# A change to a kernel

A Trainium2 kernel in Tile. Each change is traced through the code before it is run; then its result is given, and at the end why.

## The inputs

From the reference program:

~~~python
D_MODEL = 1024
BATCH = 1
SEQ = 2048
DEPTH = 1
ATTN_HEADS = 4
QK_DIM = 64
V_DIM = 2 * QK_DIM
ATTN_WIDTH = ATTN_HEADS * V_DIM
ROPE_DIM = QK_DIM // 4
ROPE_THETA = 500000.0
Q_BLOCK = 128
HYENA_WIDTH = D_MODEL // 2
HYENA_ORDER = 2
FILTER_BANDS = 16
FILTER_EMB = 2 * FILTER_BANDS + 1
FILTER_HIDDEN = 64
DECAY_TARGET = 1e-2
FAST_DECAY_PCT = 0.3
SLOW_DECAY_PCT = 1.5
Q_COLS = ATTN_HEADS * 2 * QK_DIM
K_COLS = ATTN_HEADS * 2 * QK_DIM
V_COLS = ATTN_WIDTH
HY_COLS = (HYENA_ORDER + 1) * HYENA_WIDTH
GATE_COLS = 2 * D_MODEL
IN_COLS = Q_COLS + K_COLS + V_COLS + HY_COLS + GATE_COLS
N_EXPERTS = 16
CAPACITY_FACTOR = 2
EXPERT_HIDDEN = 1024
EPS = 1e-6
kernel_name = "hybrid_diffattn_hyena_ecmoe_block"
~~~

The reference program's inputs, by name, type and shape:

~~~text
x: float32 [1, 2048, 1024]
norm1_g: float32 [1, 1024]
w_in: float32 [1, 1024, 5120]
short_conv_w: float32 [1, 3, 1536]
short_conv_b: float32 [1, 1536]
q_norm_g: float32 [1, 64]
k_norm_g: float32 [1, 64]
lambda_q1: float32 [1, 64]
lambda_k1: float32 [1, 64]
lambda_q2: float32 [1, 64]
lambda_k2: float32 [1, 64]
subln_g: float32 [1, 128]
filt_w1: float32 [1, 33, 64]
filt_b1: float32 [1, 64]
filt_w2: float32 [1, 64, 64]
filt_b2: float32 [1, 64]
filt_w3: float32 [1, 64, 64]
filt_b3: float32 [1, 64]
filt_w_out: float32 [1, 64, 2048]
filt_freq: float32 [1, 64]
hyena_skip: float32 [1, 2, 512]
w_branch_attn: float32 [1, 512, 1024]
w_branch_hyena: float32 [1, 512, 1024]
w_out: float32 [1, 1024, 1024]
norm2_g: float32 [1, 1024]
w_router: float32 [1, 1024, 16]
w_gate: float32 [1, 16, 1024, 1024]
w_up: float32 [1, 16, 1024, 1024]
w_down: float32 [1, 16, 1024, 1024]
~~~

## The kernel

This version passes the check below. Parts that the changes do not touch are left out, as marked.

~~~python
import math
from contextlib import ExitStack
import numpy as np
import concourse.bass as bass
import concourse.tile as tile
from concourse import mybir
F32 = mybir.dt.float32
F32R = mybir.dt.float32r
BF16 = mybir.dt.bfloat16
I32 = mybir.dt.int32
AF = mybir.ActivationFunctionType
ALU = mybir.AluOpType
AX = mybir.AxisListType
PSUM = bass.MemoryType.PSUM
D = 1024
L = 2048
NT = L // 128
KD = D // 128
EPS = 1e-6
NH = 4
DK = 64
CW = 512
NE = 16
CAP = 256
FH = 1024
def dap(ap, off, dims):
    return bass.AP(tensor=ap.tensor, offset=ap.offset + off, ap=dims)
# ... lines 28 to 42 stand in the diff
class Env:
    pass
def constants(E, pool):
    nc = E.nc
    E.jp = jp = pool.tile([128, 128], I32, name="jp")
    nc.gpsimd.iota(jp, pattern=[[1, 128]], base=0, channel_multiplier=-1)
    E.idf = pool.tile([128, 128], F32, name="idf")
    nc.vector.tensor_scalar(E.idf, jp, 0.0, None, ALU.is_equal)
def rsqrt(nc, dst, tmp, src):
    nc.scalar.activation(dst, src, AF.Sqrt)
    nc.vector.reciprocal(dst, dst)
    nc.vector.tensor_tensor(tmp, dst, dst, ALU.mult)
    nc.vector.tensor_tensor(tmp, tmp, src, ALU.mult)
    nc.vector.tensor_scalar(tmp, tmp, -0.5, 1.5, ALU.mult, ALU.add)
    nc.vector.tensor_tensor(dst, dst, tmp, ALU.mult)
# ... lines 58 to 64 stand in the diff
        pw = ctx.enter_context(pool_of(tc, name="pj_w", bufs=9))
        pr = ctx.enter_context(pool_of(tc, name="pj_raw", bufs=3))
        pc = ctx.enter_context(pool_of(tc, name="pj_c", bufs=1))
        ps = ctx.enter_context(pool_of(tc, name="pj_ps", bufs=4, space=PSUM))
        po = ctx.enter_context(pool_of(tc, name="pj_o", bufs=3))
        g1 = pc.tile([128, KD], F32, name="g1")
        nc.sync.dma_start(g1, dap(norm1_g, 0, [[1, 128], [128, KD]]))
        sm = pc.tile([128, 3, NT], F32, name="sm")
        uT = []
        def turn(tg, px, pt):
            xs = []
            for j in range(4):
                t = tg * 4 + j
# ... lines 78 to 83 left out
                xs.append(xt)
            uh = pu.tile([128, KD, 512], F32R, name=f"uh{tg}")
            ul = pu.tile([128, KD, 512], F32R, name=f"ul{tg}")
            for k in range(KD):
# ... lines 88 to 90 left out
                nc.scalar.activation(uh[:, k], p, AF.Copy, scale=g1[:, k:k + 1])
                nc.vector.scalar_tensor_tensor(ul[:, k], p, g1[:, k:k + 1], uh[:, k].bitcast(F32),
                                               ALU.mult, ALU.subtract)
            uT.append((uh, ul))
        def weights(c):
            w = []
            for k in range(KD):
                r = pr.tile([128, 512], F32, name="r")
                E.last_load = nc.sync.dma_start(r, w_in[0, k * 128:(k + 1) * 128, c * 512:(c + 1) * 512])
                wh = pw.tile([128, 512], F32R, name="wh")
                wl = pw.tile([128, 512], F32R, name="wl")
                split(nc, wh, wl, r)
                w.append((wh, wl))
            return w
        def token_major(w, t):
            p = ps.tile([128, 512], F32, name="p")
            uh, ul = uT[t // 4]
            j = (t % 4) * 128
            for k in range(KD):
                mm3(nc, p, (uh[:, k, j:j + 128], ul[:, k, j:j + 128]), w[k], k == 0, k == KD - 1)
            return p
        def turned(c, w, t, pq):
            p = token_major(w, t)
            s = po.tile([128, 8, DK], F32, name="s")
            b = pq.tile([128, 8, DK], F32, name="b")
            n = pq.tile([128, 24], F32, name="n")
            p3 = p.rearrange("p (g d) -> p g d", d=DK)
            nc.scalar.activation(b, p3, AF.Square)
            nc.vector.tensor_reduce(n[:, :8], b, AX.X, ALU.add)
            rsqrt_mean(nc, n[:, 8:16], n[:, 16:], n[:, :8], DK)
            nc.vector.tensor_tensor(s, p3, n[:, 8:16, None].to_broadcast([128, 8, DK]), ALU.mult)
            nc.vector.tensor_tensor(s, s, gq[:, c:c + 1, :].to_broadcast([128, 8, DK]), ALU.mult)
# ... lines 123 to 127 left out
            nc.vector.tensor_tensor(s[:, :, :16], b[:, :, :16], b[:, :, 16:32], ALU.add)
            nc.sync.dma_start((qn, kn)[c][t * 128:(t + 1) * 128, :], s.rearrange("p g d -> p (g d)"))
        with pool_of(tc, name="pj_q", bufs=2) as pq:
            with pool_of(tc, name="pj_x", bufs=4) as px, pool_of(tc, name="pj_pt", bufs=3, space=PSUM) as pt:
                turn(0, px, pt)
                w = weights(0)
                gq = pc.tile([128, 2, DK], F32, name="gq")
                nc.sync.dma_start(gq[:, 0], dap(qg, 0, [[0, 128], [1, DK]]))
                nc.sync.dma_start(gq[:, 1], dap(kg, 0, [[0, 128], [1, DK]]))
                rp = pc.tile([128, NT, 2, 16], F32, name="rp")
                nc.sync.dma_start(rp, dap(rope, 0, [[32, 128], [128 * 32, NT], [16, 2], [1, 16]]))
                cw = pc.tile([128, 12, 4], F32, name="cw")
                for j in range(3):
                    nc.sync.dma_start(cw[:, :, j], dap(conv_w, j * 1536, [[1, 128], [128, 12]]))
                nc.sync.dma_start(cw[:, :, 3], dap(conv_b, 0, [[1, 128], [128, 12]]))
                for tg in range(4):
                    for t in range(tg * 4, tg * 4 + 4):
                        turned(0, w, t, pq)
                    if tg < 3:
                        turn(tg + 1, px, pt)
            side = mlp()
            w = weights(1)
            for t in range(NT):
                turned(1, w, t, pq)
                next(side, None)
            for _ in side:
                pass
        w = weights(2)
        last = E.last_load.ins
        for t in range(NT):
            p = token_major(w, t)
            s = po.tile([128, 512], F32, name="s")
            nc.vector.tensor_copy(s, p)
            nc.sync.dma_start(vs[t * 128:(t + 1) * 128, :], s)
            with tc.issue_after(last):
                for a in range(2):
                    nc.sync.dma_start(ud[t, :, a], uT[t // 4][a][:, :, (t % 4) * 128:(t % 4 + 1) * 128].bitcast(F32))
        pz = ctx.enter_context(pool_of(tc, name="pj_z", bufs=1))
        side, done = gen(), 0
        for c in range(3):
            w = weights(3 + c)
            for b in range(4):
                i = c * 4 + b
                z = pz.tile([128, L + 2], F32, name="z")
                nc.vector.memset(z[:, 0:1], 0.0)
                nc.vector.memset(z[:, L + 1:L + 2], 0.0)
                for tg in range(4):
                    p = ps.tile([128, 512], F32, name="p")
                    for k in range(KD):
                        mm3(nc, p, (w[k][0][:, b * 128:(b + 1) * 128], w[k][1][:, b * 128:(b + 1) * 128]),
                            (uT[tg][0][:, k], uT[tg][1][:, k]), k == 0, k == KD - 1)
                    nc.scalar.activation(z[:, 1 + tg * 512:513 + tg * 512], p, AF.Copy)
                    while done * 46 < 64 * (i * 4 + tg):
                        next(side, None)
                        done += 1
                for tg in range(4):
                    s = po.tile([128, 512], F32, name="s")
                    o = tg * 512
# ... lines 186 to 194 stand in the diff
    gw = ctx.enter_context(pool_of(tc, name="ga_w", bufs=8, side="right"))
    gx = ctx.enter_context(pool_of(tc, name="ga_x", bufs=2, side="right"))
    ps = ctx.enter_context(pool_of(tc, name="ga_ps", bufs=1, side="right", space=PSUM))
    W = {}
    def weight(j):
        c, k = divmod(j, KD)
        r = gx.tile([128, 512], F32, name="gr", bufs=2)
        nc.sync.dma_start(r, w_in[0, k * 128:(k + 1) * 128, 3072 + c * 512:3584 + c * 512])
        wh = gw.tile([128, 512], F32R, name="gh")
        wl = gw.tile([128, 512], F32R, name="gl")
        split(nc, wh, wl, r)
        W[j] = wh, wl
    def u_tile(t):
# ... lines 208 to 217 stand in the diff
            for k in range(KD):
                mm3(nc, p, (u[:, 0, k], u[:, 1, k]), W[c * KD + k], k == 0, k == KD - 1)
                if t == NT - 1 and c < 3:
                    weight((c + 1) * KD + k)
                if k % 2:
                    if k < KD - 1:
                        yield
            s = gx.tile([128, 512], F32, name="go", bufs=1)
            nc.scalar.activation(s, p, AF.Tanh, scale=0.5)
            nc.sync.dma_start(sg[t * 128:(t + 1) * 128, c * 512:(c + 1) * 512], s)
            u = u_next
            yield
    ctx.close()
def attn_phase(E, qn, kn, vs, lams, subln_g, oT, filler, pieces):
    nc, tc = E.nc, E.tc
    QB = 256
    with ExitStack() as ctx:
        pc = ctx.enter_context(pool_of(tc, name="at_c", bufs=1))
        pr = ctx.enter_context(pool_of(tc, name="at_raw", bufs=2))
        pk = ctx.enter_context(pool_of(tc, name="at_k", bufs=1))
        pq = ctx.enter_context(pool_of(tc, name="at_q", bufs=2))
        px = ctx.enter_context(pool_of(tc, name="at_s", bufs=6))
        pa = ctx.enter_context(pool_of(tc, name="at_a", bufs=5))
        po = ctx.enter_context(pool_of(tc, name="at_o", bufs=2))
        ss = ctx.enter_context(pool_of(tc, name="at_ps", bufs=3, space=PSUM))
# ... lines 243 to 251 stand in the diff
        idr = pc.tile([128, 128], F32R, name="idr")
# ... lines 253 to 274 stand in the diff
                    nc.tensor.transpose(p[:, j * 128:(j + 1) * 128], s[:, j, m].rearrange("p a d -> p (a d)"), idr)
                nc.scalar.activation(K2[h][:, m, b * 512:(b + 1) * 512], p.bitcast(F32), AF.Copy)
        def prep_v(h, b):
            if b == 0:
                VV[h] = pk.tile([128, NT, 128], F32R, name="vh"), pk.tile([128, NT, 128], F32R, name="vl")
            r = pr.tile([128, 4, 128], F32, name="r")
            nc.sync.dma_start(r, dap(vs, b * 512 * 512 + h * 128, [[512, 128], [128 * 512, 4], [1, 128]]))
            split(nc, VV[h][0][:, b * 4:b * 4 + 4], VV[h][1][:, b * 4:b * 4 + 4], r)
        def prep_q(h, qb):
            r = pq.tile([128, 4, DK], F32, name="qr")
            nc.sync.dma_start(r.rearrange("p (t m) d -> p t (m d)", t=2),
                              dap(qn, qb * 256 * 512 + h * 128, [[512, 128], [128 * 512, 2], [1, 128]]))
            hl = pq.tile([128, 4, 2, 2, DK], F32R, name="qhl")
            r2 = r[:, :, None, :].to_broadcast([128, 4, 2, DK])
            split(nc, hl[:, :, 0], hl[:, :, 1], r2)
            qT = pq.tile([128, 4, 2, 128], F32R, name="qT")
            for a in range(2):
                p = sp.tile([128, 4, 128], F32R, name="pp")
                for tm in range(4):
# ... lines 294 to 299 stand in the diff
            h, qb = units[u]
            t, m, c = c8 // 4, (c8 // 2) % 2, c8 % 2
            qi = qb * 2 + t
            k2 = K2[h]
            if c8 == 0:
                QT[u] = prep_q(h, qb)
                if qb == 0:
                    HS[h] = (po.tile([128, L], F32, name="oS", bufs=1), po.tile([128, NT], F32, name="s0"),
                             po.tile([128, 3, NT], F32, name="sq"))
            qT, s0 = QT[u], HS[h][1]
            if m == 0 and c == 0:
                SM[u, t] = pq.tile([128, 12], F32, name="sm", bufs=6)
            sm = SM[u, t]
            if c == 0:
                EX[u, t, m] = px.tile([128, L], F32, name="x")
            x = EX[u, t, m]
            for i in range(2):
                o = c * 1024 + i * 512
                p = ss.tile([128, 512], F32, name="p")
                for a in range(2):
                    nc.tensor.matmul(p, qT[:, t * 2 + m, a], k2[:, m, o:o + 512], start=a == 0, stop=a == 1)
# ... lines 321 to 327 left out
            nc.scalar.activation(x, x, AF.Exp, bias=sm[:, 8 + m:9 + m], accum_out=acc)
        def combine(u, t):
# ... lines 330 to 333 left out
            nc.vector.scalar_tensor_tensor(sm[:, 11:12], sm[:, 10:11], s0[:, qb * 2 + t:qb * 2 + t + 1], nlam,
                                           ALU.mult, ALU.mult)
            nc.vector.scalar_tensor_tensor(e0, e1, sm[:, 11:12], e0, ALU.mult, ALU.add)
        def turn(u, g):
# ... lines 338 to 344 left out
            split(nc, ah, al, p)
            AH[u, g] = (ah, al)
        def values(u, g):
# ... lines 348 to 359 left out
            o2 = po.tile([128, QB], F32, name="o2")
            nc.scalar.activation(oS[:, qb * QB:(qb + 1) * QB], pv, AF.Copy)
# ... lines 362 to 366 left out
            if qb == L // QB - 1:
                finish(h)
        def finish(h):
            oS, s0, sq = HS[h]
            nc.vector.tensor_tensor(s0, s0, s0, ALU.mult)
            nc.vector.tensor_scalar(s0, s0, EPS, None, ALU.mult)
            nc.vector.scalar_tensor_tensor(s0, sq[:, 0], 1.0 / 128, s0, ALU.mult, ALU.add)
            rsqrt(nc, sq[:, 1], sq[:, 2], s0)
            for b in range(4):
                p = sp.tile([128, 512], F32, name="pp")
                for j in range(4):
                    nc.tensor.transpose(p[:, j * 128:(j + 1) * 128],
                                        sq[:, 1, b * 4 + j:b * 4 + j + 1].to_broadcast([128, 128]), E.idf)
                nc.vector.scalar_tensor_tensor(oS[:, b * 512:(b + 1) * 512], oS[:, b * 512:(b + 1) * 512], gs, p,
                                               ALU.mult, ALU.mult)
            nc.sync.dma_start(oT[h * 128:(h + 1) * 128, :], oS)
# ... lines 383 to 388 stand in the diff
            u, c8 = divmod(i, 8)
            w, g = divmod(i - LAG, 8)
            if w >= 0 and w < len(units):
                turn(w, g)
            if i < n:
                h, qb = units[u]
                if qb == 0 and h and c8 == 0:
# ... lines 396 to 401 stand in the diff
            if i - LAG - VL >= 0:
                w, g = divmod(i - LAG - VL, 8)
                if g == 0 and units[w][1] == 0 and w:
                    for b in range(4):
                        prep_v(units[w][0], b)
                values(w, g)
            v, d8 = divmod(i - 2, 8)
            if v >= 0 and v < len(units) and d8 in (3, 7):
                combine(v, d8 // 4)
KR = 32
def hyena_tables():
    f = np.float32
    pos = np.arange(L, dtype=f)
    t = (pos / f(L - 1)).astype(f)
    bands = np.linspace(1e-4, 15, 16).astype(f)
    ang = (f(2.0 * math.pi / L) * pos[:, None] * bands[None]).astype(f)
    emb = np.concatenate([t[:, None], np.cos(ang.astype(np.float64)), -np.sin(ang.astype(np.float64))], 1).astype(f)
    embT = np.ascontiguousarray(emb.T.reshape(33, 2, 1024).transpose(1, 0, 2)).reshape(66, 1024)
    deltas = np.abs(np.linspace(math.log(1e-2) / 1.5, math.log(1e-2) / 0.3, CW)).astype(f)
# ... lines 421 to 425 left out
    for i, (k, r) in enumerate(krs):
        a = 2 * np.pi * ((n1 * k) % 32) / 32
        fw = -np.sin(a) if r else np.cos(a)
        for c in range(8):
            d1[0, c, :, i, c] = fw
            d1[1, c, :, i, c] = -fw if r else fw
        inv = fw * (1 if k in (0, 16) else 2) / 4096
# ... lines 433 to 436 left out
    tg = np.zeros((17, 128, 3, 128))
    for k1 in range(17):
        a = 2 * np.pi * ((n2[:, None] * (k1 + 32 * n2[None])) % 4096) / 4096
        tf[k1, :, 0], tf[k1, :, 1] = np.cos(a), np.sin(a)
        tg[k1, :, 0], tg[k1, :, 1], tg[k1, :, 2] = -np.sin(a).T, np.cos(a).T, np.sin(a).T
# ... lines 442 to 444 left out
    def parts(a):
# ... lines 446 to 449 left out
        hi = top(a)
        return np.ascontiguousarray(np.stack([hi, top(a - hi)], -2))
    return {"embT": embT, "decay": decay, "d1": parts(d1.reshape(2, 128, 256)), "d3": parts(d3.reshape(128, 256)),
            "tf": parts(tf.reshape(17, 128, 256)), "tg": parts(tg.reshape(17, 128, 384)),
# ... lines 454 to 460 left out
def filter_mlp(E, w, tabs, hsd):
    nc, tc = E.nc, E.tc
    with pool_of(tc, name="fl_m", bufs=1, side="right") as pm, pool_of(tc, name="fl_ps", bufs=2, space=PSUM) as ps:
        bf = pm.tile([128, 4], F32, name="bf")
        for i, n in enumerate(("b1", "b2", "b3", "freq")):
            for s in range(2):
                nc.sync.dma_start(bf[s * 64:(s + 1) * 64, i:i + 1], dap(w[n], 0, [[1, 64], [1, 1]]))
# ... lines 468 to 479 left out
        def sine(p, out, layer):
            a = pm.tile([128, 512], F32, name="a")
            k = pm.tile([128, 512], F32, name="k")
            nc.vector.tensor_scalar(a, p, bf[:, layer:layer + 1], bf[:, 3:4], ALU.add, ALU.mult)
            nc.vector.tensor_scalar(k, a, 1 / TWO_PI, MAGIC, ALU.mult, ALU.add)
            nc.vector.tensor_scalar(k, k, -MAGIC, None, ALU.add)
            for c in (C1, C2, C3):
                nc.vector.scalar_tensor_tensor(a, k, -c, a, ALU.mult, ALU.add)
# ... lines 488 to 490 left out
        for layer, wt in enumerate((w1, w2)):
# ... lines 492 to 498 left out
        for i in range(4):
# ... lines 500 to 504 left out
            nc.scalar.activation(r, f, AF.Copy)
            nc.vector.tensor_tensor(f[64:], f[64:], r[64:].bitcast(F32), ALU.subtract)
            nc.sync.dma_start(hsd[:64, i * 512:(i + 1) * 512], r[:64].bitcast(F32))
            nc.sync.dma_start(hsd[64:, i * 512:(i + 1) * 512], f[64:])
            yield
def filter_gen(E, w, tabs, hsd, filt):
    nc, tc = E.nc, E.tc
    with pool_of(tc, name="fl_o", bufs=2, side="right") as po, pool_of(tc, name="fg_ps", bufs=2, space=PSUM) as ps:
        for ct in range(4):
            for o in range(2):
                wo = po.tile([128, 2, 128], F32, name="wo", bufs=1)
                for s in range(2):
                    nc.sync.dma_start(wo[s * 64:(s + 1) * 64], w["w_out"][0].rearrange("h (o s c) -> h o s c", o=2, s=2)
                                      [:, o, :, ct * 128:(ct + 1) * 128])
                weo = po.tile([128, 2, 128], F32, name="weo", bufs=1)
                nc.vector.tensor_tensor(weo[:, 0], wo[:, 0], wo[:, 1], ALU.add)
                nc.vector.tensor_tensor(weo[:, 1], wo[:, 0], wo[:, 1], ALU.subtract)
                wh = po.tile([128, 2, 128], F32R, name="woh")
                wl = po.tile([128, 2, 128], F32R, name="wol")
                split(nc, wh, wl, weo)
                for i in range(4):
                    dc = po.tile([128, 512], F32, name="dc")
                    nc.sync.dma_start(dc, tabs["decay"][ct * 128:(ct + 1) * 128, i * 512:(i + 1) * 512])
                    hs = po.tile([128, 512], F32R, name="hs")
                    nc.gpsimd.dma_start(hs, hsd[:, i * 512:(i + 1) * 512])
                    fs = []
                    for s in range(2):
                        p = ps.tile([128, 512], F32, name="fq")
                        for a, ww in enumerate((wh, wl)):
                            nc.tensor.matmul(p, ww[:, s], hs, start=a == 0, stop=a == 1)
                        f = po.tile([128, 512], F32, name="fo")
                        nc.vector.tensor_tensor(f, p, dc, ALU.mult)
                        fs.append(f)
                        if s == 0:
                            yield
                    if i == 0:
                        c = po.tile([128, 1], F32, name="c0")
# ... lines 542 to 548 stand in the diff
    vscr, z1 = scr["v"], scr["z1"]
    with pool_of(tc, name="hy_d", bufs=1) as pd, ExitStack() as right:
        with ExitStack() as ctx:
            pc = ctx.enter_context(pool_of(tc, name="hy_c", bufs=1))
            pb = ctx.enter_context(pool_of(tc, name="hy_b", bufs=1))
            pk = ctx.enter_context(pool_of(tc, name="hy_k", bufs=1))
            s2 = ctx.enter_context(pool_of(tc, name="hy_s2", bufs=3, space=PSUM))
            early = ctx.enter_context(ExitStack())
            p1 = early.enter_context(pool_of(tc, name="hy_1", bufs=2))
            s1 = early.enter_context(pool_of(tc, name="hy_s1", bufs=4, space=PSUM))
            d1 = pc.tile([128, 2, 2, 256], F32R, name="d1")
# ... lines 560 to 562 left out
            with pool_of(tc, name="hy_e", bufs=1) as pe:
# ... lines 564 to 566 left out
                for o in range(2):
                    nc.sync.dma_start(sk[:, o], dap(skip, o * CW, [[64, 8], [1, 64]]))
# ... lines 569 to 571 left out
                nc.scalar.activation(skb, p.rearrange("p (o g) -> p o g", o=2), AF.Copy)
            TF = {}
            def forward(k):
                if k not in TF:
                    TF[k] = pc.tile([128, 2, 256], F32R, name=f"tf{k}")
                    nc.gpsimd.dma_start(TF[k], tabs["tf"][k])
                return TF[k]
            def split_pool(hi, lo, src):
                nc.scalar.activation(hi, src, AF.Copy)
                nc.gpsimd.tensor_tensor(lo, src, hi.bitcast(F32), ALU.subtract)
            def parts_of(jobs):
                todo = [(src, hf * 8 + q) for src, hf in jobs for q in range(8)]
                loads, ready = [], []
                def load():
                    src, q = todo.pop(0)
                    r = p1.tile([128, 4, 128], F32, name="zr")
                    nc.sync.dma_start(r, dap(src, q * 512, [[8192, 128], [128, 4], [1, 128]]))
                    loads.append(r)
                def cut():
# ... lines 591 to 594 left out
                    ready.append((zh, zl))
# ... lines 596 to 605 left out
            def first(it, v, side, busy=False):
                B = (pb.tile([128, KR, 256], F32R, name="bh"), pb.tile([128, KR, 256], F32R, name="bl"))
                for q in range(8):
                    zh, zl = next(it)
                    for a in range(2):
# ... lines 611 to 616 left out
                        hi, lo = (b[:, :, c:c + 16].rearrange("p k (g c) -> p k g c", g=2) for b in B)
                        split(nc, hi, lo, p.rearrange("p g k c -> p k g c"))
                    if busy or q % 2:
                        next(side, None)
# ... lines 621 to 630 left out
            def spectrum(it, s, side, busy=False):
                B = first(it, s, side, busy)
                for k0 in range(0, 17, 2):
# ... lines 634 to 640 left out
                    nc.scalar.activation(SP[k0 // 2][:, :, s], p[:, :n], AF.Copy)
                    next(side, None)
                    if not busy and k0 % 4 == 0:
                        next(side, None)
            def conv(it, hf, side):
                B = first(it, 0, side)
                V = {}
                def back(k):
# ... lines 649 to 656 left out
                    nc.scalar.activation(vo, v, AF.Copy)
                    if 0 < k < 16:
                        dst, n, sv = k * 2, 256, vo
                    else:
                        dst, n, sv = k // 16, 128, vo[:, :, :128]
                    nc.sync.dma_start(dap(vscr, hf * 256 * 4096 + dst * 128, [[4096, 128], [128 * 4096, 2], [1, n]]), sv)
                def negative(k):
                    t = pt.tile([128, 2, 128], F32R, name="tn")
                    nc.scalar.activation(t, forward(k)[:, :, 128:].bitcast(F32), AF.Copy, scale=-1.0)
                    return t
                N = {k: negative(k) for k in range(2)}
                for k in range(17 + 2):
                    if k < 17:
                        G = pt.tile([128, 2, 384], F32R, name="tg")
                        nc.gpsimd.dma_start(G, tabs["tg"][k])
# ... lines 672 to 681 left out
                    if k < 17:
# ... lines 683 to 686 left out
                        nc.vector.tensor_tensor(a[:, 0], a[:, 0], kx[:, 1], ALU.add)
                        nc.vector.tensor_tensor(a[:, 1], a[:, 1], kx[:, 0], ALU.subtract)
# ... lines 689 to 692 left out
                    next(side, None)
            def last(o, hf):
                src = (hyc, z1)[o]
                st, zg = {}, {}
                io = [[8192, 128], [128, 4], [1, 128]]
                for j in range(18):
                    q = hf * 16 + j
                    if j < 16:
                        r = p3.tile([128, 2, 2, 128], F32, name="vr")
                        nc.sync.dma_start(r, dap(vscr, q * 2 * 32768, [[256, 128], [32768, 2], [128, 2], [1, 128]]))
                        if j % 2 == 0:
                            z = p3.tile([128, 4, 128], F32, name="z")
                            g = p3.tile([128, 4, 128], F32, name="g")
                            nc.sync.dma_start(z, dap(src, q * 256, io))
                            nc.sync.dma_start(g, dap(hyc, (o + 1) * CW * L + q * 256, io))
                            zg[j // 2] = z, g
                        st[j] = [r]
                    if 1 <= j < 17:
                        vh = p3.tile([128, 2, 2, 128], F32R, name="vh")
                        vl = p3.tile([128, 2, 2, 128], F32R, name="vl")
                        split(nc, vh, vl, st[j - 1][0])
                        st[j - 1] += vh, vl
                    yield
                    if j >= 2:
# ... lines 717 to 724 left out
                        for i in range(2):
                            nc.scalar.activation(z[:, w][:, i], z[:, w][:, i], AF.Copy,
                                                 scale=skb[:, o, q * 2 + i:q * 2 + i + 1])
                        nc.vector.tensor_tensor(z[:, w], z[:, w], p, ALU.add)
                        nc.vector.tensor_tensor(z[:, w], z[:, w], g[:, w], ALU.mult)
                        if j % 2:
                            nc.sync.dma_start(dap((z1, hT)[o], (q - 1) * 256, io), z)
# ... lines 732 to 736 left out
            side = twice(filler)
            it = parts_of([(filt[0, 0], 0), (filt[0, 1], 0)])
            for s in range(2):
                spectrum(it, s, side, True)
            for _ in side:
# ... lines 742 to 746 left out
            p3 = right.enter_context(pool_of(tc, name="hy_3", bufs=2, side="right"))
            s1 = right.enter_context(pool_of(tc, name="hy_sr", bufs=4, side="right", space=PSUM))
            s3 = ctx.enter_context(pool_of(tc, name="hy_s3", bufs=1, space=PSUM))
            jobs = []
            for o in range(2):
                for hf in range(2):
                    jobs += [(filt[o, 0], hf), (filt[o, 1], hf), ((hyc, z1)[o], hf)]
            AHEAD[0] = 3
            it = parts_of(jobs[2:])
            for o in range(2):
                for hf in range(2):
                    if o or hf:
                        spectrum(it, 0, side)
                        spectrum(it, 1, side)
                    for _ in side:
                        pass
                    conv(it, hf, side)
                    side = last(o, hf)
        def rest():
            yield from side
            right.close()
        then(rest())
def merge_phase(E, x, sg, oT, hT, w_pa, w_ph, w_o, norm2_g, w_router, out, u2d, aff, steps):
    nc, tc = E.nc, E.tc
    LEAD = 3
    with ExitStack() as ctx:
# ... lines 773 to 778 left out
        def weight(n, w, k):
            r = pg.tile([128, D], F32, name="sg")
            nc.sync.dma_start(r, w[0, k * 128:(k + 1) * 128, :])
            hi = pw.tile([128, D], F32R, name=f"w{n}h{k}")
            lo = pw.tile([128, D], F32R, name=f"w{n}l{k}")
            split(nc, hi, lo, r)
            W[n, k] = hi, lo
        def wc(n, k, c):
            return W[n, k][0][:, c * 512:(c + 1) * 512], W[n, k][1][:, c * 512:(c + 1) * 512]
        def load(n, t):
            r = pb.tile([128, 4, 128], F32, name="r")
            if n == "a":
                nc.sync.dma_start(r, dap(oT, t * 128, [[L, 128], [128 * L, 4], [1, 128]]))
            else:
                for i in range(2):
                    nc.sync.dma_start(r[i * 64:(i + 1) * 64], dap(hT, (i * 16 + t) * 8192,
                                                                  [[128, 64], [262144, 4], [1, 128]]))
            g = pa.tile([128, D], F32, name="ga") if n == "a" else pg.tile([128, D], F32, name="sg")
            a = 0 if n == "a" else D
            nc.sync.dma_start(g, sg[t * 128:(t + 1) * 128, a:a + D])
            BR[n, t] = r, None, g
        def cut(n, t):
            r, _, g = BR[n, t]
            hi = pb.tile([128, 4, 128], F32R, name="hi", bufs=3)
            lo = pb.tile([128, 4, 128], F32R, name="lo", bufs=3)
            split(nc, hi, lo, r)
            BR[n, t] = hi, lo, g
        def branch(n, t, c):
            hi, lo, g = BR[n, t]
            cs = slice(c * 512, (c + 1) * 512)
            p = sb.tile([128, 512], F32, name="pb")
            for k in range(4):
                mm3(nc, p, (hi[:, k], lo[:, k]), wc(n, k, c), k == 0, k == 3)
            nc.vector.scalar_tensor_tensor(g[:, cs], g[:, cs], 1.0, p, ALU.add, ALU.mult)
            if n == "h":
                a = BR["a", t][2]
                nc.vector.tensor_tensor(a[:, cs], a[:, cs], g[:, cs], ALU.add)
        def turn(t):
            g = BR["a", t][2]
            mT = (p1.tile([128, KD, 128], F32R, name="mh"), p1.tile([128, KD, 128], F32R, name="ml"))
            for c in range(2):
# ... lines 820 to 823 left out
                hi, lo = mT[0][:, c * 4:c * 4 + 4], mT[1][:, c * 4:c * 4 + 4]
                nc.scalar.activation(hi, p, AF.Copy, scale=0.5)
                nc.vector.scalar_tensor_tensor(lo, p, 0.5, hi.bitcast(F32), ALU.mult, ALU.subtract)
            MT[t] = mT
        def onward(t, c):
            mT, xt = MT[t], XT[t]
            p = so.tile([128, 512], F32, name="po")
            for k in range(KD):
                mm3(nc, p, (mT[0][:, k], mT[1][:, k]), wc("o", k, c), k == 0, k == KD - 1)
            cs = slice(c * 512, (c + 1) * 512)
            nc.vector.tensor_tensor(xt[:, cs], xt[:, cs], p, ALU.add)
# ... lines 835 to 844 left out
        def turn_u(t):
            u = U2[t]
            uT = p1.tile([128, KD, 128], F32, name="uT")
# ... lines 848 to 876 left out
        st = ctx.enter_context(pool_of(tc, name="mg_st", bufs=2, side="right", space=PSUM))
# ... lines 878 to 880 left out
        nc.sync.dma_start(g2, dap(norm2_g, 0, [[0, 128], [1, D]]))
        wr = pw.tile([128, KD, NE], F32, name="wr")
        nc.sync.dma_start(wr, dap(w_router, 0, [[NE, 128], [128 * NE, KD], [1, NE]]))
        for k in range(KD):
# ... lines 885 to 915 left out
def topk_phase(E, aff, pool, scr, ps):
    nc, tc = E.nc, E.tc
    with ExitStack() as ctx:
# ... lines 919 to 921 left out
        same = scr.tile([128, 128], F32, name="same")
# ... lines 923 to 932 left out
        nc.gpsimd.iota(one23, pattern=[[1, 3]], base=1, channel_multiplier=0, allow_small_or_imprecise_dtypes=True)
        E.iota = pool.tile([128, CAP], BF16, name="iota")
        io = scr.tile([128, CAP], F32, name="io")
        nc.gpsimd.iota(io, pattern=[[1, CAP]], base=-CAP, channel_multiplier=0, allow_small_or_imprecise_dtypes=True)
        nc.vector.tensor_copy(E.iota, io)
        tok = scr.tile([128, NT], F32, name="tok")
        nc.gpsimd.iota(tok, pattern=[[0, NT]], base=0, channel_multiplier=1, allow_small_or_imprecise_dtypes=True)
        til = scr.tile([128, NT], F32, name="til")
        nc.gpsimd.iota(til, pattern=[[1, NT]], base=0, channel_multiplier=0, allow_small_or_imprecise_dtypes=True)
        E.val = pool.tile([128, NT, NE, 5], BF16, name="val")
# ... lines 943 to 955 left out
        def search(x, nbits):
# ... lines 957 to 960 left out
            for b in range(nbits - 2, -1, -2):
                cnt = pw.tile([128, 3], F32, name="cnt")
                for j in range(3):
                    junk = pw.tile([128, 256], BF16, name="junk")
                    nc.vector.tensor_scalar(junk, x, cand[:, j:j + 1], None, ALU.is_ge, ALU.add,
# ... lines 966 to 968 left out
                if b:
                    base = pw.tile([128, 3], F32, name="base")
                    nc.vector.tensor_scalar(base, one23, float(1 << (b - 2)), thr, ALU.mult, ALU.add)
                k = pw.tile([128, 4], F32, name="k")
                nc.vector.tensor_scalar(k[:, :3], p, CAP - 0.5, None, ALU.is_gt, ALU.add, accum_out=k[:, 3:4])
                if b:
                    cand = pw.tile([128, 3], F32, name="cand")
                    nc.vector.scalar_tensor_tensor(cand, k[:, 3:4].to_broadcast([128, 3]), float(1 << b), base,
                                                   ALU.mult, ALU.add)
                old, thr = thr, pw.tile([128, 1], F32, name="thr")
                E.last_search = nc.vector.scalar_tensor_tensor(thr, k[:, 3:4], float(1 << b), old, ALU.mult, ALU.add)
# ... lines 980 to 982 left out
        nc.vector.tensor_tensor(rest, aff, E.val[:, :, :, 2], ALU.subtract)
        nc.vector.tensor_copy(E.val[:, :, :, 3], rest)
        nc.vector.tensor_tensor(E.val[:, :, :, 4], rest, E.val[:, :, :, 3], ALU.subtract)
# ... lines 986 to 989 left out
        nc.vector.tensor_scalar(top, top, t1, 16384.0, ALU.subtract, ALU.mult)
        nc.vector.tensor_tensor(low, low, top, ALU.add)
# ... lines 992 to 1000 left out
        E.pos = pool.tile([128, NT, NE], F32, name="pos")
        need = scr.tile([128, NE], F32, name="need")
        sel = scr.tile([128, NT, NE], F32, name="sel")
        before = scr.tile([128, NT, NE], F32, name="before")
        def place(es):
# ... lines 1006 to 1011 left out
            nc.scalar.activation(ge, a[:, :, 8:], AF.Copy)
            for k in (1, 2, 4, 8):
                nc.vector.tensor_tensor(b[:, :, 8:], a[:, :, 8:], a[:, :, 8 - k:8 + NT - k], ALU.add)
# ... lines 1015 to 1020 left out
            nc.vector.tensor_scalar(need[:, es], q, -1.0, float(CAP), ALU.mult, ALU.add)
# ... lines 1022 to 1025 left out
            nc.vector.tensor_tensor(s, s, ge[:, 0], ALU.add)
            nc.vector.tensor_tensor(f, p[:, 1], nb, ALU.min)
            nc.vector.tensor_tensor(f, f, p[:, 0], ALU.add)
            nc.vector.scalar_tensor_tensor(E.pos[:, :, es], f, -float(CAP), s, ALU.add, ALU.mult)
        place(slice(0, 1))
        return lambda: place(slice(1, NE))
def moe_phase(E, aff, u2d, wg, wu, wd, out):
    nc, tc = E.nc, E.tc
    rows = out.rearrange("b l d -> (b l) d")
    with ExitStack() as ctx:
        pc = ctx.enter_context(pool_of(tc, name="me_c", bufs=1))
        pr = ctx.enter_context(pool_of(tc, name="me_r", bufs=3))
# ... lines 1038 to 1040 left out
        po = ctx.enter_context(pool_of(tc, name="me_o", bufs=2))
        pi = ctx.enter_context(pool_of(tc, name="me_i", bufs=6))
        IX, XT, HT, OH = {}, {}, {}, {}
        def weight(w, e, j, down, early=False):
            r = pr.tile([128, 2048], F32, name="r")
            if down:
                v = r.rearrange("p (k c) -> p k c", c=1024)
                nc.sync.dma_start(v, dap(w, (e * FH + j * 256) * D, [[D, 128], [128 * D, 2], [1, D]]))
            else:
                v = r.rearrange("p (k c) -> p k c", c=256)
                nc.sync.dma_start(v, dap(w, e * D * FH + j * 256, [[FH, 128], [128 * FH, KD], [1, 256]]))
            hi = pw.tile([128, 2048], F32R, name="wh")
            lo = pw.tile([128, 2048], F32R, name="wl")
            if early:
                nc.scalar.activation(hi, r, AF.Copy)
                nc.gpsimd.tensor_tensor(lo, r, hi.bitcast(F32), ALU.subtract)
            else:
                split(nc, hi, lo, r)
            c = 1024 if down else 256
            return hi.rearrange("p (k c) -> p k c", c=c), lo.rearrange("p (k c) -> p k c", c=c)
        def onehot(e):
            OH[e] = []
            for t in range(NT):
                oh = pi.tile([128, CAP], BF16, name="oh", bufs=NT)
                nc.vector.tensor_scalar(oh, E.iota, E.pos[:, t, e:e + 1], None, ALU.is_equal)
                OH[e].append(oh)
        def index(e, p):
# ... lines 1068 to 1076 left out
            last = nc.vector.scalar_tensor_tensor(ix, f[:, :, 1], 128.0, f[:, :, 0], ALU.mult, ALU.add)
            nc.vector.tensor_tensor(g, f[:, :, 2], f[:, :, 3], ALU.add)
            nc.vector.tensor_tensor(g, g, f[:, :, 4], ALU.add)
# ... lines 1080 to 1085 left out
        def turn(e):
            xg = IX[e][2]
            xh = px.tile([128, KD, CAP], F32R, name="xh")
            xl = px.tile([128, KD, CAP], F32R, name="xl")
            for c in range(4):
                p = sg.tile([128, 2, CAP], F32, name="pg") if e == 0 else st.tile([128, 2, CAP], F32, name="pt")
# ... lines 1092 to 1095 left out
                split(nc, xh[:, c * 2:c * 2 + 2], xl[:, c * 2:c * 2 + 2], p)
            XT[e] = xh, xl
        def hidden(e):
# ... lines 1099 to 1101 left out
            for j in range(4):
# ... lines 1103 to 1105 left out
                for w in (wg, wu):
                    wt = weight(w, e, j, False, e == 0 and j < 2)
                    p = sg.tile([128, 2, CAP], F32, name="pg")
                    for f in range(2):
                        for k in range(KD):
                            mm3(nc, p[:, f], (wt[0][:, k, f * 128:(f + 1) * 128], wt[1][:, k, f * 128:(f + 1) * 128]),
                                (xh[:, k], xl[:, k]), k == 0, k == KD - 1)
                    ps.append(p)
                s = po.tile([128, 2, CAP], F32, name="s")
                nc.scalar.activation(s, ps[0], AF.Silu)
                nc.vector.tensor_tensor(s, s, ps[1], ALU.mult)
                split(nc, hh[:, 2 * j:2 * j + 2], hl[:, 2 * j:2 * j + 2], s)
            HT[e] = hh, hl
        def down(e):
            hh, hl = HT[e]
            ix, g, _ = IX[e]
            ys = [sy.tile([128, 512], F32, name="py") for _ in range(4)]
# ... lines 1123 to 1131 left out
            for s in range(2):
                y = po.tile([128, D], F32, name="y")
                for c in range(2):
                    nc.scalar.activation(y[:, c * 512:(c + 1) * 512], ys[s * 2 + c], AF.Copy, scale=g[:, s:s + 1])
                nc.gpsimd.indirect_dma_start(out=rows, out_offset=bass.IndirectOffsetOnAxis(ap=ix[:, s:s + 1], axis=0),
                                             in_=y, in_offset=None, compute_op=ALU.add)
        with pool_of(tc, name="tk_s", bufs=1) as scr, pool_of(tc, name="tk_ps", bufs=2, space=PSUM) as ps:
            place_rest = topk_phase(E, aff, pc, scr, ps)
            onehot(0)
            last = index(0, ps.tile([128, 2, 5], F32, name="p"))
            with tc.issue_after(last.ins):
                place_rest()
        st = ctx.enter_context(pool_of(tc, name="me_st", bufs=1, space=PSUM))
        sg = ctx.enter_context(pool_of(tc, name="me_sg", bufs=3, space=PSUM))
# ... lines 1146 to 1154 left out
_INS = ["x", "norm1_g", "w_in", "short_conv_w", "short_conv_b", "q_norm_g", "k_norm_g", "lambda_q1", "lambda_k1",
        "lambda_q2", "lambda_k2", "subln_g", "filt_w1", "filt_b1", "filt_w2", "filt_b2", "filt_w3", "filt_b3",
        "filt_w_out", "filt_freq", "hyena_skip", "w_branch_attn", "w_branch_hyena", "w_out", "norm2_g", "w_router",
        "w_gate", "w_up", "w_down"]
def rope_table():
    f = np.float32
    pos = np.arange(L, dtype=f)
# ... lines 1162 to 1165 left out
def block(tc, A, out):
    nc = tc.nc
    E = Env()
    E.nc, E.tc = nc, tc
    def scratch(name, shape):
        return nc.dram_tensor("s_" + name, shape, F32, kind="Internal").ap()
    qn, kn, vs = (scratch(n, (L, 512)) for n in ("qn", "kn", "vs"))
    hyc, sg = scratch("hyc", (1536, L)), scratch("sg", (L, 2048))
    ud = scratch("ud", (NT, 128, 2, KD, 128))
    filt, hsd = scratch("filt", (2, 2, CW, L)), scratch("hsd", (128, L))
    hs = {"v": scratch("v", (CW, KR, 128)), "z1": scratch("z1", (CW, L))}
    oT, hT, u2 = scratch("oT", (CW, L)), scratch("hT", (CW, L)), scratch("u2", (L, D))
    with pool_of(tc, name="con", bufs=1) as pool:
        constants(E, pool)
# ... lines 1180 to 1189 stand in the diff
        hyena_phase(E, hyc, filt, A["hyena_skip"], A, hs, hT, filler, merge)
        moe_phase(E, aff, u2, A["w_gate"], A["w_up"], A["w_down"], out)
def kernel(**inputs):
    import concourse.bacc as bacc
    from concourse.bass_utils import run_bass_kernel_spmd
    nc = bacc.Bacc("TRN2", target_bir_lowering=False, num_devices=1)
    given = {n: inputs[n] for n in _INS}
    given.update(hyena_tables(), rope=rope_table())
    arrays, A = {}, {}
    for n, a in given.items():
        a = np.ascontiguousarray(a)
        arrays["in_" + n] = a
        A[n] = nc.dram_tensor("in_" + n, a.shape, mybir.dt.from_np(a.dtype), kind="ExternalInput").ap()
    out = nc.dram_tensor("out_0_dram", (1, L, D), F32, kind="ExternalOutput").ap()
    with tile.TileContext(nc) as tc:
        block(tc, A, out)
    r = run_bass_kernel_spmd(nc, [arrays], core_ids=[0])
    return r.results[0]["out_0_dram"]
~~~

## The check

Each version is built for the chip and then run in the instruction-level simulator with its race detector on. The run must end, and the outputs must be finite and agree with the reference within bounds. A version can fail by a data race, a semaphore race, a deadlock, NaN or inf, wrong values, a read of memory that it has not written, or a refusal by the build. The simulator fills memory that was never written with NaN and refuses most reads of bytes that still belong to an earlier tile. Tile gives a tile its slot at its first write; tiles of one tag take their slots in the order in which the code first writes them, while other ready work may be reordered; a deadlock over slots is found when the kernel is built.

## Change 1, to the kernel above

~~~diff
--- before.py
+++ after.py
@@ -28,15 +28,16 @@
 def flat(ap):
     return dap(ap, 0, [[1, int(np.prod(ap.shape))]])
 def split(nc, hi, lo, src):
-    nc.scalar.activation(hi, src, AF.Copy)
+    i = nc.scalar.activation(hi, src, AF.Copy)
     nc.vector.tensor_tensor(lo, src, hi.bitcast(F32), ALU.subtract)
+    return i
 def mm3(nc, out, a, b, start, stop):
     nc.tensor.matmul(out, a[0], b[0], start=start, stop=False)
     nc.tensor.matmul(out, a[0], b[1], start=False, stop=False)
     nc.tensor.matmul(out, a[1], b[0], start=False, stop=stop)
-def store_l1(nc, dst, base, ct, tg, s):
+def store_l1(queue, dst, base, ct, tg, s):
     for h in range(2):
-        nc.sync.dma_start(dap(dst, base + ((ct * 2 + h) * 16 + tg * 4) * 8192, [[128, 64], [8192, 4], [1, 128]]),
+        queue.dma_start(dap(dst, base + ((ct * 2 + h) * 16 + tg * 4) * 8192, [[128, 64], [8192, 4], [1, 128]]),
                           s[h * 64:(h + 1) * 64].rearrange("p (a b) -> p a b", b=128))
 def pool_of(tc, **kw):
     return tc.tile_pool(reuse_waits="tile", **kw)
@@ -58,7 +59,7 @@
 def rsqrt_mean(nc, dst, tmp, ss, n):
     nc.vector.tensor_scalar(ss, ss, 1.0 / n, EPS, ALU.mult, ALU.add)
     rsqrt(nc, dst, tmp, ss)
-def proj_phase(E, x, norm1_g, w_in, conv_w, conv_b, qg, kg, rope, qn, kn, vs, hyc, ud, mlp, gen):
+def proj_phase(E, x, norm1_g, w_in, conv_w, conv_b, qg, kg, rope, qn, kn, vs, hyc, ud, sg, mlp, gen):
     nc, tc = E.nc, E.tc
     with ExitStack() as ctx:
         pu = ctx.enter_context(pool_of(tc, name="pj_u", bufs=1))
@@ -186,9 +187,16 @@
                     nc.vector.tensor_scalar(s, z[:, o + 1:o + 513], cw[:, i, 1:2], cw[:, i, 3:4], ALU.mult, ALU.add)
                     nc.vector.scalar_tensor_tensor(s, z[:, o:o + 512], cw[:, i, 0:1], s, ALU.mult, ALU.add)
                     nc.vector.scalar_tensor_tensor(s, z[:, o + 2:o + 514], cw[:, i, 2:3], s, ALU.mult, ALU.add)
-                    store_l1(nc, hyc, c * CW * L, b, tg, s)
+                    store_l1(nc.sync, hyc, c * CW * L, b, tg, s)
         for _ in side:
             pass
+        w = weights(6)
+        E.tail = []
+        for t in range(NT):
+            p = token_major(w, t)
+            s = po.tile([128, 512], F32, name="s")
+            E.tail.append(nc.scalar.activation(s, p, AF.Tanh, scale=0.5))
+            nc.scalar.dma_start(sg[t * 128:(t + 1) * 128, :512], s)
 def gate_steps(E, ud, w_in, sg):
     nc, tc = E.nc, E.tc
     ctx = ExitStack()
@@ -208,10 +216,10 @@
         u = gx.tile([128, 2, KD, 128], F32R, name="gu")
         nc.gpsimd.dma_start(u, ud[t])
         return u
-    for j in range(KD):
+    for j in range(KD, 2 * KD):
         weight(j)
     u = u_tile(0)
-    for c in range(4):
+    for c in range(1, 4):
         for t in range(NT):
             u_next = u_tile((t + 1) % NT) if (c, t) != (3, NT - 1) else None
             p = ps.tile([128, 512], F32, name="gp")
@@ -243,9 +251,6 @@
         st = ctx.enter_context(pool_of(tc, name="at_pt", bufs=2, space=PSUM))
         sv = ctx.enter_context(pool_of(tc, name="at_pv", bufs=1, space=PSUM))
         sp = ctx.enter_context(pool_of(tc, name="at_pp", bufs=1, space=PSUM))
-        lv = pc.tile([128, 4, DK], F32, name="lv")
-        for i, a in enumerate(lams):
-            nc.sync.dma_start(lv[:, i], dap(a, 0, [[0, 128], [1, DK]]))
         gs = pc.tile([128, 1], F32, name="gs")
         nc.sync.dma_start(gs, dap(subln_g, 0, [[1, 128], [1, 1]]))
         nc.vector.tensor_scalar(gs, gs, 0.8, None, ALU.mult)
@@ -253,22 +258,17 @@
         nc.vector.tensor_copy(idr, E.idf)
         ones = pc.tile([128, 1], F32, name="ones")
         nc.vector.memset(ones, 1.0)
-        ls = pc.tile([128, 4], F32, name="ls")
-        nc.vector.tensor_tensor(lv[:, 0], lv[:, 0], lv[:, 1], ALU.mult)
-        nc.vector.tensor_tensor(lv[:, 2], lv[:, 2], lv[:, 3], ALU.mult)
-        nc.vector.tensor_reduce(ls[:, 0:1], lv[:, 0], AX.X, ALU.add)
-        nc.vector.tensor_reduce(ls[:, 1:2], lv[:, 2], AX.X, ALU.add)
-        nc.scalar.activation(ls[:, 0:2], ls[:, 0:2], AF.Exp)
-        nc.vector.tensor_tensor(ls[:, 2:3], ls[:, 0:1], ls[:, 1:2], ALU.subtract)
-        nc.vector.tensor_scalar(ls[:, 2:3], ls[:, 2:3], -1.0, -0.2, ALU.mult, ALU.add)
-        nlam = ls[:, 2:3]
         def prep_k(h, b):
             if b == 0:
                 K2[h] = pk.tile([128, 2, L], F32R, name="k2")
             r = pr.tile([128, 4, 2, DK], F32, name="r")
-            nc.sync.dma_start(r, dap(kn, b * 512 * 512 + h * 128, [[512, 128], [128 * 512, 4], [DK, 2], [1, DK]]))
+            (nc.sync if h else nc.gpsimd).dma_start(r, dap(kn, b * 512 * 512 + h * 128, [[512, 128], [128 * 512, 4], [DK, 2],
+                                                                                    [1, DK]]))
             s = pr.tile([128, 4, 2, 2, DK], F32R, name="s")
-            split(nc, s[:, :, :, 0], s[:, :, :, 1], r)
+            i = split(nc, s[:, :, :, 0], s[:, :, :, 1], r)
+            if h == 0:
+                tc.add_manual_dep(E.tail[b + 8].ins, i.ins.name, mybir.DependencyInfo(
+                    mybir.DependencyClass.NoSync, mybir.DependencyReason.DATA), reason="order")
             for m in range(2):
                 p = sp.tile([128, 512], F32R, name="pp")
                 for j in range(4):
@@ -294,6 +294,19 @@
                     nc.tensor.transpose(p[:, tm], hl[:, tm, a].rearrange("p a d -> p (a d)"), idr)
                 nc.scalar.activation(qT[:, :, a], p.bitcast(F32), AF.Copy)
             return qT
+        def minus_lambda():
+            lv = pc.tile([128, 4, DK], F32, name="lv")
+            for i, a in enumerate(lams):
+                nc.sync.dma_start(lv[:, i], dap(a, 0, [[0, 128], [1, DK]]))
+            ls = pc.tile([128, 4], F32, name="ls")
+            nc.vector.tensor_tensor(lv[:, 0], lv[:, 0], lv[:, 1], ALU.mult)
+            nc.vector.tensor_tensor(lv[:, 2], lv[:, 2], lv[:, 3], ALU.mult)
+            nc.vector.tensor_reduce(ls[:, 0:1], lv[:, 0], AX.X, ALU.add)
+            nc.vector.tensor_reduce(ls[:, 1:2], lv[:, 2], AX.X, ALU.add)
+            nc.scalar.activation(ls[:, 0:2], ls[:, 0:2], AF.Exp)
+            nc.vector.tensor_tensor(ls[:, 2:3], ls[:, 0:1], ls[:, 1:2], ALU.subtract)
+            nc.vector.tensor_scalar(ls[:, 2:3], ls[:, 2:3], -1.0, -0.2, ALU.mult, ALU.add)
+            return ls[:, 2:3]
         units = [(h, qb) for h in range(NH) for qb in range(L // QB)]
         K2, VV, HS, QT, SM, EX, PV, AH = {}, {}, {}, {}, {}, {}, {}, {}
         def scores(u, c8):
@@ -383,6 +396,7 @@
         LAG, VL, done = 11, 2, 0
         for b in range(4):
             prep_k(0, b)
+        for b in range(4):
             prep_v(0, b)
         n = len(units) * 8
         for i in range(n + LAG + VL):
@@ -396,6 +410,8 @@
                     for b in range(4):
                         prep_k(h, b)
                 scores(u, c8)
+                if i == 0:
+                    nlam = minus_lambda()
             while done * (n + LAG) < pieces * (i + 1):
                 next(filler)
                 done += 1
@@ -542,7 +558,7 @@
                         nc.vector.tensor_tensor(c, fs[0][:, 0:1], fs[1][:, 0:1], ALU.add)
                         nc.vector.tensor_scalar(fs[0][:, 0:1], c, 0.5, None, ALU.mult)
                     for s in range(2):
-                        store_l1(nc, filt, (o * 2 + s) * CW * L, ct, i, fs[s])
+                        store_l1(nc.sync, filt, (o * 2 + s) * CW * L, ct, i, fs[s])
                     yield
 def hyena_phase(E, hyc, filt, skip, tabs, scr, hT, filler, then):
     nc, tc = E.nc, E.tc
@@ -1180,10 +1196,10 @@
         aff = pool.tile([128, NT, NE], F32, name="aff")
         fw = {n[5:]: A[n] for n in A if n.startswith("filt_")}
         proj_phase(E, A["x"], A["norm1_g"], A["w_in"], A["short_conv_w"], A["short_conv_b"], A["q_norm_g"],
-                   A["k_norm_g"], A["rope"], qn, kn, vs, hyc, ud, lambda: filter_mlp(E, fw, A, hsd),
+                   A["k_norm_g"], A["rope"], qn, kn, vs, hyc, ud, sg, lambda: filter_mlp(E, fw, A, hsd),
                    lambda: filter_gen(E, fw, A, hsd, filt))
         filler = gate_steps(E, ud, A["w_in"], sg)
-        attn_phase(E, qn, kn, vs, [A["lambda_" + n] for n in ("q1", "k1", "q2", "k2")], A["subln_g"], oT, filler, 200)
+        attn_phase(E, qn, kn, vs, [A["lambda_" + n] for n in ("q1", "k1", "q2", "k2")], A["subln_g"], oT, filler, 150)
         def merge(steps):
             merge_phase(E, A["x"], sg, oT, hT, A["w_branch_attn"], A["w_branch_hyena"], A["w_out"], A["norm2_g"],
                         A["w_router"], out, u2, aff, steps)
~~~

### Trace

1. The hunks, in order.
- `split` returns its ScalarE instruction.
- `store_l1` takes a queue; both call sites pass `nc.sync`.
- `proj_phase` gains `sg`, and a tail: `weights(6)` (tags r, wh, wl), 16 times `token_major` (PSUM tag p, bufs 4), Tanh into tag s (bufs 3), a ScalarE-queue DMA to `sg[..., :512]`, and the list `E.tail`.
- `gate_steps` preloads weights 8..15 and runs c = 1..3.
- `attn_phase` loses the early lv/ls block.
- `prep_k` loads head 0 on the GpSimd queue and adds a NoSync edge for h == 0.
- `minus_lambda` holds the old block; it is called at i == 0 after `scores`.
- The head-0 prep loop is split: four `prep_k`, then four `prep_v`.
- `block` passes `sg`, and `pieces` goes from 200 to 150.

2. Does the tail compute the same gate columns? `weights(c)` reads `w_in[0, k*128:(k+1)*128, c*512:(c+1)*512]`; c = 6 gives 3072:3584. The old gate c = 0 read `3072 + c * 512:3584 + c * 512`, the same columns. The old lhsT was `u[:, 0, k]`, loaded from `ud[t]`, which is a copy of `uT[t // 4][a][:, :, (t % 4) * 128:...]`. `token_major` reads `uh[:, k, j:j + 128]` with j = (t % 4)*128, so t = 0, 7, 15 use uT[0] at 0, uT[1] at 384, uT[3] at 384. Tanh with `scale=0.5` and the destination `:512` equal the old c = 0. The first matmul has `start` at k == 0 on a fresh one-bank tile. ScalarE may read PSUM, and the DMA is float32 SBUF to float32 DRAM with no cast, which is legal on the ACT queue. The values match.

3. Slots in the tail. `pw` has bufs=9 and each `weights` call takes 8 wh and 8 wl. Chunk 6, k = 0 takes the ninth slot; k = 1 needs chunk 5's k = 0 released, whose readers are the c = 2 conv matmuls, all written earlier and independent of chunk 6. `pu` belongs to `ctx`, and the tail is indented inside the `with ExitStack()`, so uT is live. Tag s holds `[128, 512]` float32, 2 KiB, the size already in use. `gen`'s pools are closed by `for _ in side` before the tail. No pool grows.

4. Gate weights. The preload fills W[8..15] in 8 gh slots. At c = 1 the matmuls read `W[c * KD + k]` = W[8..15], present. At t = 15, `weight((c + 1) * KD + k)` makes W[16 + k] right after the last read of W[8 + k], which frees its slot; c = 2 makes W[24..31]; `c < 3` stops at c = 3. `u_next` for (1, 15) is tile 0, and for (3, 15) None. Columns 512:2048 of `sg` are written by c = 1..3 and 0:512 by step 2, so merge's `sg[t*128:(t+1)*128, a:a + D]` reads only written bytes. The sg writer is traced before the reader under one tensor name, and Tile orders the two accesses.

5. Does the filler run dry? Each (c, t) yields at k = 1, 3, 5 and once at the end (k = 7 fails `k < KD - 1`), so 4 yields; the total is 3*16*4 = 192, against 256 before. `next(filler)` has no default. n = 4*8*8 = 256, n + LAG = 267, and i runs to 268. At i = 0: 0 < 150 gives done 1. At i = 133: done*267 < 20100 gives done 76. At i = 268: done*267 < 40350 gives done 152. 152 ≤ 192, so no StopIteration, and 40 yields are left for hyena. The old figures were ceil(53800/267) = 202 and 54 left. Hyena uses `next(side, None)` and then drains with `for _ in side:`; the body of `twice` is left out. An earlier end of the generator only closes the gate pools sooner.

6. Names. `K2` and `VV` are assigned before `prep_k(0, b)` is called. `nlam` is assigned in the body of `attn_phase` at i == 0, where `i < n` holds. `combine` reads it as a closure, first when `divmod(i - 2, 8)` gives d8 = 3, at i = 5; for i = 0, 1 v is −1 and the call is skipped. So ls[:, 2:3] is written before its first read. `minus_lambda`'s own `i` is local. The removed block carried only its own DMA and data waits, which move with it. The Exp on `ls[:, 0:2]` sits among the softmax Exps on ScalarE and writes no accumulator; `ls[:, 3]` is never read.

7. The GpSimd load of kn. Source and tile r are both float32, so it is a plain SWDGE copy. The pattern `[[512, 128], [128 * 512, 4], [DK, 2], [1, DK]]` has 512-byte runs, as its last two dims are contiguous, 128*4 = 512 per DMA. At b = 3 the last element is 3*262144 + 127*512 + 3*65536 + 127 = 1048191 < 2048*512. Rows are written by `turned(1, ...)` through `(qn, kn)[c]`, and Tile's dependency on kn orders the load after them whatever the queue. GpSimd issues only a DMA here and touches no PSUM.

8. The manual edge. The documented form is `add_manual_dep(from_inst, to_inst.name, ...)`. Indices are b + 8 = 8..11 of 16, in range, and `.ins` is the attribute already used in `E.last_load.ins`. Both ends are ScalarE activations, whose queue the Trainium skill, "PSUM — Partial Sum Buffer", calls strict FIFO, so a NoSync edge is only an order. Reading one: Tanh t = 8 + b precedes split b. That follows trace order and cannot form a cycle.

9. Reading two, as a test: the first argument waits on the second, so split b precedes Tanh 8 + b. Could that close a cycle? Split b writes an `at_raw` s tile, which may reuse addresses of proj tiles. If those belonged to wh/wl or uT[3], release would need the matmuls of t = 15; those need a p slot (bufs=4) freed by Tanh 11, which waits on split 3. A cycle would then depend on pool addresses. The at_c pool and at_raw come first on the left, over `pj_u`'s first tiles. Per partition uh0 is 8*512*4 = 16 KiB; at_raw needs r 2*2 KiB and s 2*4 KiB = 12 KiB after under 2 KiB of at_c, which falls in uh0, last read at t = 3. But split 2 needs an s slot freed by the transposes of b = 0 into PSUM `at_pp`; the pools ss, st, sv, sp take 7 banks, and which bank sp gets is not printed. This stays open only under reading two, and the argument names `from_inst`, `to_inst` give reading one.

10. Split prep loop. Tag r (bufs=2) is shared by `prep_k` and `prep_v`, both 2 KiB. The first writes now run k0..k3, v0..v3. k2 needs k0's split, v0 needs k2's split, all earlier in the code. The s slots are freed by transposes that need `idr` and `pp` only. With `reuse_waits="tile"`, early attention tiles wait on the release of the proj tiles they overlay.

11. Weighing. Values, coverage of `sg`, the yield count and `nlam` all close on printed lines. The only doubt is a build-time cycle or refusal at the manual edge, which the documented direction removes. The riskiest new access is the early split of head 0's keys beside the running tail, closed by `add_manual_dep(E.tail[b + 8].ins, i.ins.name, ...)` pointing forward in trace order; next is `next(filler)`, closed by 152 ≤ 192. The forecast is a pass.

Verdict before the run: it passes the check (chance of passing: 82 in 100).

### Result

The version deadlocked.

~~~text
DeadlockException: Deadlock detected!
Tile p_5508 (needed by I-5509, InstMatmult from kernel.py::35) is waiting for a slot of tag 'p' (without tag= or offset=, a tile's tag is its name) of pool 'pj_ps' (bufs=4); all of that tag's slots are held by p_5396, p_5424, p_5452, p_5480.
If the tiles on a line above must be live at the same time, raise bufs= for their tag or give some of them another tag.
  line 1220, in kernel: with tile.TileContext(nc) as tc:
~~~

## Trying a fix

Step 9's second reading: pj_ps tag p, bufs=4, is full of p_5396, p_5424, p_5452, p_5480, 28 apart like tail tiles, so p_5508 waits. The first argument waits, so a Tanh waits for a later-traced split. The repair swaps the ends; which split blocks is unprinted.

~~~diff
--- before.py
+++ after.py
@@ -268,5 +268,5 @@
             i = split(nc, s[:, :, :, 0], s[:, :, :, 1], r)
             if h == 0:
-                tc.add_manual_dep(E.tail[b + 8].ins, i.ins.name, mybir.DependencyInfo(
+                tc.add_manual_dep(i.ins, E.tail[b + 8].ins.name, mybir.DependencyInfo(
                     mybir.DependencyClass.NoSync, mybir.DependencyReason.DATA), reason="order")
             for m in range(2):
~~~

Each split of head 0 now waits for Tanh 8 + b, which is traced earlier and needs nothing from attention, so all 16 tail tiles can release their p slots. Both ends stay on ScalarE, no tile or pool grows, and the values do not change. The remaining risk is a later fault that the deadlock hid, such as a race on the head-0 load. The yield count of 152 against 192 still holds, so a pass is likely. Chance of passing: 87 in 100.

The patched version passed the check.

The pass confirms that this edge's direction closed the cycle, since the swap is the one line altered. It does not show which Tanh or split blocked, and the patched version was not run on a chip. The deadlock is cured, but with more order than needed: no value passes from Tanh 8 + b to split b. What is given up is any start of split b ahead of Tanh 8 + b. No other printed line calls `add_manual_dep`.

## Why change 1 failed

The rule is that the first argument of `add_manual_dep` waits on the second. It follows from the two runs: with the tail Tanh first the build deadlocks, and with the split first it passes.

An instruction that frees a pool slot must not wait on a later one whose own tiles or inputs need work that lies behind that slot. In the kernel before the change there is no such tail and no such edge; each p tile's readers wait on nothing of attention's, so its slots always come free.

The split's side of the cycle likely runs through an attention tile that overlays a projection tile released only by later tail matmuls, directly or through its s slot and the transposes. The message does not name that tile, and the addresses are not printed.

On a chip. The build stops while the instructions are being ordered, so no program exists and nothing reaches a chip.

The trace in hindsight. Step 8 took "Reading one: Tanh t = 8 + b precedes split b" from the parameter names. Step 9 built the right kind of cycle, a p slot "freed by Tanh 11, which waits on split 3". It then dropped it with "the argument names `from_inst`, `to_inst` give reading one". The direction was assumed, not checked. Step 8's close, "That follows trace order and cannot form a cycle", is false for the edge as written; it holds for the patched version, where the ends are swapped.

`tc.issue_after(ins)`, used in this kernel as `tc.issue_after(last)`, adds an edge to `ins` from each instruction that the block traces on its engine. Read the same way, "from" is the waiter. The change may have meant this direction: head 0's key loads moved to GpSimd, and an edge from mid-tail would fit pulling the splits ahead of Tanh 8..11.

Step 11's "pointing forward in trace order" and "which the documented direction removes" are false. Step 9's placing of at_raw over uh0 rested on addresses that are not printed. The counts in steps 5 and 7 (152 of 192, 202, 1048191) recount correctly.

To carry over. When a change adds `add_manual_dep`, settle which argument waits before closing the step; here the first one does. If an instruction that frees a pool slot is made to wait on one written later, check whether the later one's tiles or inputs need work that lies behind that slot.
